# A change to a kernel

A Trainium2 kernel in raw Bass. Each change is traced through the code before it is run; then its result is given, and at the end why.

## The inputs

From the reference program:

~~~python
D_MODEL = 1024
BATCH = 1
SEQ = 1024
DEPTH = 1
DEC_BATCH = 8
DEC_SEQ = 16
PAST_LEN = 128
CHUNK = 64
WINDOW = 128
W_CHUNKS = WINDOW // CHUNK
HEAD_DIM = 64
N_HEADS = D_MODEL // HEAD_DIM
N_KV_HEADS = 4
GROUP = N_HEADS // N_KV_HEADS
Q_DIM = N_HEADS * HEAD_DIM
KV_DIM = N_KV_HEADS * HEAD_DIM
D_CONV = D_MODEL
CONV_W = 3
D_FF = ((8 * D_MODEL // 3 + 255) // 256) * 256
EPS = 1e-6
NEG_INF = -1e30
SCALE = HEAD_DIM ** -0.5
SPLITS = list(np.cumsum([D_CONV, D_CONV, D_CONV, Q_DIM, KV_DIM, KV_DIM, D_MODEL]))
IN_COLS = 3 * D_CONV + Q_DIM + 2 * KV_DIM + 2 * D_MODEL
kernel_name = "hybrid_shortconv_swa_sink_stream_step"
_drawn_inputs = setup_inputs
def setup_inputs(seed: int = 0) -> dict:
    key = jax.random.key(seed)
    ks = jax.random.split(key, 18)
    f32 = jnp.float32
    cache_len = min(WINDOW, PAST_LEN)
    nrm = lambda k, shape, s: jax.random.normal(k, shape, f32) * s
    return {
        "x_prompt": nrm(ks[0], (BATCH, SEQ, D_MODEL), 1.0),
        "x_sample": nrm(ks[1], (DEC_BATCH, DEC_SEQ, D_MODEL), 1.0),
        "state_conv": nrm(ks[2], (DEPTH, DEC_BATCH, CONV_W - 1, D_CONV), 1.0),
        "cache_k": nrm(ks[3], (DEPTH, DEC_BATCH, cache_len, N_KV_HEADS, HEAD_DIM), 1.0),
        "cache_v": nrm(ks[4], (DEPTH, DEC_BATCH, cache_len, N_KV_HEADS, HEAD_DIM), 1.0),
        "norm_mix_w": 1.0 + nrm(ks[5], (DEPTH, D_MODEL), 0.02),
        "w_in": nrm(ks[6], (DEPTH, D_MODEL, IN_COLS), D_MODEL ** -0.5),
        "conv_w": nrm(ks[7], (DEPTH, CONV_W, D_CONV), CONV_W ** -0.5),
        "q_norm_w": 1.0 + nrm(ks[8], (DEPTH, HEAD_DIM), 0.02),
        "k_norm_w": 1.0 + nrm(ks[9], (DEPTH, HEAD_DIM), 0.02),
        "sinks": nrm(ks[10], (DEPTH, N_HEADS), 0.5),
        "w_out": nrm(ks[11], (DEPTH, D_MODEL, D_MODEL), D_MODEL ** -0.5),
        "norm_ffn_w": 1.0 + nrm(ks[12], (DEPTH, D_MODEL), 0.02),
        "w_gate": nrm(ks[13], (DEPTH, D_MODEL, D_FF), D_MODEL ** -0.5),
        "w_up": nrm(ks[14], (DEPTH, D_MODEL, D_FF), D_MODEL ** -0.5),
        "w_down": nrm(ks[15], (DEPTH, D_FF, D_MODEL), D_FF ** -0.5),
    }
def setup_inputs(seed=0):
    import zlib
    import numpy as np
    out = dict(_drawn_inputs(seed))
    spreads = {}
    factors = {'q_norm_w': 8.0, 'sinks': 64.0, 'norm_ffn_w': 4.287}
    for name, (base, spread) in spreads.items():
        noise = np.random.default_rng([zlib.crc32(name.encode()), seed]).standard_normal(out[name].shape)
        drawn = base * np.exp(spread * noise) if base else spread * noise
        out[name] = __import__('jax').numpy.asarray(drawn.astype(out[name].dtype))
    for name, factor in factors.items():
        out[name] = (out[name] * factor).astype(out[name].dtype)
    return out
~~~

## The kernel

This version passes the check below. Parts that the changes do not touch are left out, as marked.

~~~python
from contextlib import ExitStack
import numpy as np
import concourse.bass as bass
from concourse import mybir
F32, F32R, BF16 = mybir.dt.float32, mybir.dt.float32r, mybir.dt.bfloat16
ALU = mybir.AluOpType
ACT = mybir.ActivationFunctionType
AX_X = mybir.AxisListType.X
P = 128
D = 1024
SEQ = 1024
DEC_B, DEC_T = 8, 16
TOK = SEQ + DEC_B * DEC_T
NT = TOK // P
NG = 3
G = TOK // NG
KT = D // P
HD = 64
NH, NKV = D // HD, 4
NV = NKV * HD
# ... lines 21 to 34 left out
Q_SLAB = 4
PAIR_SLAB = 12
OUT_SLAB = 52
FEAT = 2
Q_FEAT, PAIR_FEAT, OUT_FEAT = Q_SLAB - FEAT, PAIR_SLAB - FEAT, OUT_SLAB - FEAT
FFN_SLAB = 60
STEPS = 8
SLOTS = 3 * STEPS
PASSES = ((0, 0), (0, 1), (1, 0))
DU = 5
# ... lines 45 to 48 left out
HALF = (256, 320)
# ... lines 50 to 57 left out
BANK_OF_PROD = (0, 1, 2, 3, 1, 3, 2)
# ... lines 59 to 100 left out
def build(nc, io):
    ctx = ExitStack()
    with ctx:
# ... lines 104 to 119 left out
        ([O], [xn_f, wbc_f, raw_f0, raw_f1, ring_o]) = overlay(
            "o_space", KT * TOK * 4,
            [("O", [P, KT, TOK], F32)],
# ... lines 123 to 133 left out
        ([xn_p, scratch_p, wbc_p, ones_f, blockones], [sq_split], [Pb, PT, q_lo, k_lo, ksmp], [act0], [S_f, ring_s, p1_f]) = overlay(
            "act0_space", act_bytes,
            [("xn_p", [P, 2, D], F32), ("scratch_p", [P, D], F32), ("wbc_p", [P, D], F32), ("ones_f", [P, P], F32), ("blockones", [P, P], F32R)],
            [("sq_split", [P, 2, 2, G], F32R)],
# ... lines 138 to 141 left out
        ([A, U, S, k_full, halves], [act1], [ring_a, u3_f]) = overlay(
            "act1_space", act_bytes,
            [("branch", [P, 2, TOK], F32), ("u", [P, UW], F32), ("gate", [P, 2, G], F32), ("k_full", [P, 2 * P], F32),
# ... lines 145 to 162 left out
        ident = sb("ident", [P, P])
# ... lines 164 to 166 left out
        stT = sb("stT", [P, DEC_B, 2, KT])
        cwT = sb("cwT", [P, 3, KT])
# ... lines 169 to 177 left out
        kr = A[:, 0, :].rearrange("p (r g) -> p r g", r=NG)
        kout = A[:, 1, 0:4 * P].rearrange("p (t c) -> p t c", t=2)
        rows_st, rows_cw = A[:, 1, 4 * P:5 * P], A[0:24, 1, 5 * P:6 * P]
        tout = U[0:2 + 2 * DEC_B, 0:D]
        banks = ctx.enter_context(nc.psum_tensor("banks", [P, 8, 512], F32))
        scores = banks[:, 3:5, :].rearrange("p b (h k) -> p (b h) k", k=2 * P)
        const_in = sem("const_in")
        x_in = [sem(f"x_in{t}") for t in range(NT)]
        raw_in = [sem("raw_in0"), sem("raw_in1")]
        cache_in = [sem("cache_in0"), sem("cache_in1")]
# ... lines 188 to 194 left out
        bank_free = [sem(f"bank_free{g}") for g in range(NG)]
        smallT, small_done = sem("smallT"), sem("small_done")
        v_ready, v_half_used, v_done = sem("v_ready"), sem("v_half_used"), sem("v_done")
        h_sq, h_lo_sq = sem("head_sq"), sem("head_sq_lo")
        h_ms, h_sd, h_rs = sem("head_ms"), sem("head_sd"), sem("head_rs")
        kt_ready, kout_done = sem("kt_ready"), sem("kout_done")
# ... lines 201 to 220 left out
        kstore_out = sem("kstore_out")
        w_in = io["w_in"][0].rearrange("(k p) c -> p k c", p=P)
        w_q = io["w_in"][0][:, Q_OFF:Q_OFF + D].rearrange("(k p) (a s j d) -> p k a s j d", p=P, a=2, s=2, j=4)
        w_gate = io["w_gate"][0].rearrange("(k p) c -> p k c", p=P)
        w_up = io["w_up"][0].rearrange("(k p) c -> p k c", p=P)
        w_out = io["w_out"][0].rearrange("(k p) n -> p k n", p=P)
        w_down = io["w_down"][0].rearrange("(k p) n -> p k n", p=P)
        xp = io["x_prompt"][0].rearrange("(t p) d -> t p d", p=P)
        xsm = io["x_sample"].rearrange("b t d -> (b t) d")
        yp = io["y_prompt"][0].rearrange("(t p) d -> t p d", p=P)
        ysm = io["y_sample"].rearrange("b t d -> (b t) d")
        cache_k = io["cache_k"][0].rearrange("b n h d -> b n (h d)")
        cache_v = io["cache_v"][0].rearrange("b n h d -> b n (h d)")
# ... lines 234 to 261 left out
        def mix_block(i, which):
# ... lines 263 to 265 left out
            bank, col = (2 * odd + h, 0) if t0 != t1 else (h, HD * odd)
            return banks[:, base + bank, :].rearrange("p (k c) -> p k c", k=4)[:, :, col:col + w]
# ... lines 268 to 272 left out
        def _(sp):
            def load(slab, halves_of):
                if not (isinstance(slab.n, int) and slab.n < 2):
                    sp.wait_ge(w_lo, slab.n - 1)
                for dst, src in halves_of:
                    sp.dma_start(dst, src).then_inc(raw_in[slab.slot], 16)
            def cols(slab, w, c0):
                dst = raw[slab.slot][:, :].rearrange("p (k c) -> p k c", k=KT)
                load(slab, [(dst[:, h:h + 4, :], w[:, h:h + 4, bass.ds(c0, P)]) for h in (0, 4)])
            def x_tile(t):
                sp.dma_start(X[:, t, :], xp[t] if t < NT - 1 else xsm).then_inc(x_in[t], 16)
# ... lines 284 to 288 left out
            sp.dma_start(wbc_p[:, :], io["norm_mix_w"][0].partition_broadcast(P)).then_inc(wbc_in, 16)
# ... lines 290 to 293 left out
                x_tile(t)
            cols(Slab(2), w_in, K_OFF)
            cols(Slab(3), w_in, K_OFF + P)
            with sp.Fori(0, 2) as i:
                for j in range(4):
                    slab = Slab(Q_SLAB + j, 4, i)
                    dst = raw[slab.slot][:, :].rearrange("p (k s c) -> p k s c", k=KT, s=2)
                    load(slab, [(dst[:, :, h, :], w_q[:, :, bass.ds(i, 1), h, j, :].rearrange("p k a d -> p k (a d)"))
                                for h in range(2)])
            def pair_loads(i):
                for jj in range(2):
                    for c, off in enumerate((H_OFF, C_OFF, B_OFF, GC_OFF)):
                        cols(Slab(PAIR_SLAB + 4 * jj + c, 10, i), w_in, off + (2 * i + jj) * P)
                for jj in range(2):
                    cols(Slab(PAIR_SLAB + 8 + jj, 10, i), w_in, GA_OFF + (2 * i + jj) * P)
            with sp.Fori(0, 2) as i:
                pair_loads(i)
            with sp.Fori(2, 4) as i:
                pair_loads(i)
            def rows(slab, w, k0, hf):
                load(slab, [(raw[slab.slot][:, k * 512:(k + 1) * 512],
# ... lines 315 to 321 stand in the diff
            for c in range(4):
                for hf in range(2):
                    rows(Slab(OUT_SLAB + 2 * c + hf), w_out, 2 * c, hf)
            sp.wait_ge(m_lo, 4)
            sp.dma_start(wbc_f[:, :], io["norm_ffn_w"][0].partition_broadcast(P)).then_inc(wbc_in, 16)
            def raw_is_free(r):
                if r >= 2:
                    sp.wait_ge(f_lo, SLOT0[r - 1])
            def load_pair(p, c, m):
                r = pair_unit(p, c, m)
                raw_is_free(r)
                w = (w_gate, w_up)[m]
                for k in range(0, KT, 2):
                    dst = raw_f[r % 2][:, k * FC:(k + 2) * FC].rearrange("p (k c) -> p k c", k=2)
                    sp.dma_start(dst, w[:, k:k + 2, c * FC:(c + 1) * FC]).then_inc(f_raw[r % 2], 16)
            def load_down(p, c):
                r = down_unit(p, c)
                raw_is_free(r)
                for hf in range(2):
                    for k in range(2):
                        at = k * D + hf * 512
                        sp.dma_start(raw_f[r % 2][:, at:at + 512], w_down[:, 2 * c + k, hf * 512:(hf + 1) * 512])\
                            .then_inc(f_raw[r % 2], 16)
            def store_rows(p):
                row0 = ROW0[down_unit(p, NCH - 1)]
                for hf in range(2):
                    for n, t in enumerate(PASS_TILES[p]):
                        sp.wait_ge(y_free, row0 + len(PASS_TILES[p]) * hf + n + 1)
                        dst = yp[t] if t < NT - 1 else ysm
                        sp.dma_start(dst[:, hf * 512:(hf + 1) * 512], X[:, t, hf * 512:(hf + 1) * 512]).then_inc(y_out, 16)
# ... lines 352 to 361 left out
            sp.wait_ge(y_out, 16 * 2 * NT)
        @block.gpsimd
        def _(gp):
            gp.memset(ident[:, :], 0.0).then_inc(consts_made, 1)
            gp.wait_ge(consts_made, 1)
            gp.affine_select(out=ident[:, :], in_=ident[:, :], compare_op=ALU.not_equal, fill=1.0, base=0,
# ... lines 368 to 392 left out
            gp.dma_start(rows_st, io["state_conv"][0].rearrange("b r (j c) -> (b r j) c", c=P)).then_inc(const_in, 16)
            gp.dma_start(rows_cw, io["conv_w"][0].rearrange("w (j c) -> (w j) c", c=P)).then_inc(const_in, 16)
            for s in range(2):
                gp.dma_start(qnw[HD * s:HD * (s + 1), :], io["q_norm_w"].rearrange("a d -> d a")).then_inc(const_in, 16)
                gp.dma_start(knw[HD * s:HD * (s + 1), :], io["k_norm_w"].rearrange("a d -> d a")).then_inc(const_in, 16)
            gp.dma_start(sinkb[:, :], io["sinks"][0].partition_broadcast(P)).then_inc(const_in, 16)
            sink_rows = io["sinks"][0].rearrange("(a r) -> r a", a=2)
            for r in range(8):
                gp.dma_start(sinkS[DEC_T * r:DEC_T * (r + 1), :], sink_rows[r].partition_broadcast(DEC_T),
                             allow_slow_non_contiguous=True).then_inc(const_in, 16)
# ... lines 403 to 440 left out
            gp.dma_start(io["new_v_prompt"][0, 0].rearrange("n h d -> n (h d)"), V[:, NT - 1, :]).then_inc(small_out, 16)
            gp.dma_start(io["new_v_sample"][0].rearrange("b n h d -> (b n) (h d)"), V[:, NT, :]).then_inc(small_out, 16)
            def stage_q(i, t):
                par, q = t % 2, STEPS * i + t
# ... lines 445 to 448 left out
                q_t = O[:, 4 * i:4 * i + 4, t * P:(t + 1) * P]
                gp.tensor_copy(q_hi[:, par, :, :], q_t)
                q_s = O[:, 4 * i:4 * i + 4, SEQ + t * DEC_T:SEQ + (t + 1) * DEC_T]
                for s in range(2):
                    own = ones2[:, s:s + 1].broadcast_to([P, 4 * DEC_T]).rearrange("p (h c) -> p h c", h=4)
                    gp.tensor_tensor(qs[:, par, s, :, :], q_s, own, ALU.mult)
            def stage_k(i, t):
                par, q = t % 2, STEPS * i + t
                for dst in (k_hi[:, par, :], k_full[:, :]):
                    ins = gp.tensor_tensor(dst, kT[:, i, t * P:(t + 2) * P], qnw[:, :].broadcast_to([P, 2 * P]), ALU.mult)
# ... lines 459 to 463 left out
            def stage_low_v(i, t):
                par, q = t % 2, STEPS * i + t
                for b in range(0, 4, 2):
                    ins = gp.tensor_tensor(q_lo[:, b:b + 2, :], O[:, 4 * i + b:4 * i + b + 2, t * P:(t + 1) * P],
                                           q_hi[:, par, b:b + 2, :].bitcast(F32), ALU.subtract)
                ins.then_inc(qk_staged, 1)
                if t == 0:
                    if i:
                        gp.wait_ge(s3_done, SLOTS * i)
                    gp.tensor_tensor(ksmp[:, :], kT[:, i, SEQ + P:SEQ + 2 * P], qnw[:, :].broadcast_to([P, P]), ALU.mult)
# ... lines 474 to 479 left out
            for i in range(2):
                for j in range(4):
                    slab = Slab(Q_SLAB + j + 1, 4, i)
                    gp.wait_ge(w_hi, slab.n + 1)
                    for g in range(NG):
# ... lines 485 to 490 left out
                        head_low((3 * j + g) % 2, 3 * (Q_FEAT + 4 * i + j) + g)
                        if (i, j, g) == (1, 2, 2):
                            for gg in range(NG):
                                gp.wait_ge(bank_free[gg], Q_FEAT + 4)
                            gp.wait_ge(pads_done, 3)
                            gp.wait_ge(const_in, 16 * 15)
# ... lines 497 to 502 left out
            for i in range(2):
                for t in range(STEPS):
                    split_lo_quarters(Slab(PAIR_SLAB + t + 1, 10, i))
                    if t + 1 < STEPS:
# ... lines 507 to 511 left out
            with gp.Fori(2, 4) as i:
# ... lines 513 to 515 left out
            gp.dma_start(io["new_conv_prompt"][0, 0], tout[0:2, :]).then_inc(small_out, 16)
            gp.dma_start(io["new_conv_sample"][0].rearrange("b r c -> (b r) c"), tout[2:2 + 2 * DEC_B, :])\
# ... lines 518 to 547 left out
        def _(act):
# ... lines 549 to 594 left out
            def head_squares(bank, w):
# ... lines 596 to 598 left out
                act.activation(S[:, bank[1], :], banks[:, bank[0], 0:G], ACT.Square)
                act.activation(sq_split[:, bank[1], 0, :], banks[:, bank[0], 0:G], ACT.Square).then_inc(h_sq, 1)
            def head_root(bank, w, f, scale, bias):
                act.wait_ge(h_ms, w + 1)
                if not isinstance(f, int) or f > 0:
                    act.wait_ge(bank_free[bank[0]], f)
                act.activation(kr[:, bank[0], :], banks[:, 5 + bank[1], 0:G], ACT.Sqrt, bias=bias, scale=scale).then_inc(h_sd, 1)
            def cache_loads(i, t):
                act.dma_start(ck[:, t % 2, :], cache_k[t][:, bass.ds(i * P, P)]).then_inc(cache_in[t % 2], 16)
                act.dma_start(cv[:, t % 2, :], cache_v[t][:, bass.ds(i * P, P)]).then_inc(cache_in[t % 2], 16)
            act.wait_ge(norm_lo, 2 * NT)
            cache_loads(0, 0)
            for w in range(6):
                head_squares((w % 3, w % 2), w)
                head_root((w % 3, w % 2), w, w // 3, 1.0 / HD, eps[:, :])
                if w == 2:
                    split_hi(Slab(4), "f", 0)
            with act.Fori(0, 2) as i:
                for j in range(4):
                    split_hi(Slab(Q_SLAB + j + 1, 4, i), "f", Q_FEAT + 4 * i + j - 1)
                    for g in range(NG):
# ... lines 620 to 629 stand in the diff
                for s in range(2):
                    own = slice(HD * s, HD * (s + 1))
                    for e in range(2):
                        half = slice(HD * e, HD * (e + 1))
                        if u < 2:
                            dst = O[half, bass.ds(4 * i + 2 * s + u, 1), t * P:(t + 1) * P].rearrange("p a q -> p (a q)")
                            src = banks[own, 7, e * P:(e + 1) * P]
                        else:
                            dst = O[half, bass.ds(4 * i + 2 * s, 2), SEQ + t * DEC_T:SEQ + (t + 1) * DEC_T]
                            src = banks[own, 7, HD * s:HD * (s + 1)].rearrange("p (b e q) -> p b e q", e=2, q=DEC_T)[:, :, e, :]
                        ins = act.activation(dst, src, ACT.Copy, scale=0.5)
                ins.then_inc(o_done, 1)
            def exps(i, t, u):
                z, par = SLOTS * i + 3 * t + u, t % 2
                p = Pb[:, (3 * t + u) % 2]
                n = 4 if u < 2 else 1
                act.wait_ge(soft_done, 5 * z + 2)
                for h in range(n):
                    act.activation(p[:, h, :], scores[:, h, :], ACT.Exp, bias=soft[:, 2, h:h + 1],
                                   accum_out=soft[:, 4, h:h + 1])
                act.wait_ge(soft_done, 5 * z + 3)
                act.activation(soft[:, 5, 0:n], soft[:, 3, 0:n], ACT.Exp).then_inc(exp_done, 1)
                act.wait_ge(soft_done, 5 * z + 5)
                for h in range(n):
                    ins = act.activation(p[:, h, :], p[:, h, :], ACT.Copy, scale=soft[:, 6, h:h + 1])
                ins.then_inc(p_ready, 1)
            def unit(i, c, g):
                f = PAIR_FEAT + 10 * i + c
                bank = banks[:, g, 0:G]
# ... lines 659 to 665 stand in the diff
                    e = 12 * i + (3 * jj if kind == 3 else 6 + 3 * jj) + g
                    act.wait_ge(gemm_ready, 3 * f + g + 1)
                    slot = (3 * jj + g) % 2
# ... lines 669 to 687 stand in the diff
                for g in range(NG):
                    unit(i, 9, g)
            def merged_hi(c):
                act.wait_ge(merged, 1 + (6 * (c + 1) if c != 1 else 24))
                if c == 1:
                    act.wait_ge(small_out, 64)
                if c >= 2:
                    slab_is_done(act, "d", 2 * (c - 2) + 1)
                act.activation(acts[c % 2][:, :, 0, :], O[:, 2 * c:2 * c + 2, :], ACT.Copy).then_inc(m_hi, 1)
            merged_hi(0)
            with act.Fori(2, 4) as i:
                for c in range(10):
                    split_hi(Slab(PAIR_SLAB + c + 1, 10, i), "f", PAIR_FEAT + 10 * i + c - 1)
                    for g in range(NG):
                        unit(i, c, g)
            for c in range(4):
                for hf in range(2):
                    n = 2 * c + hf
                    if n < 7:
                        split_hi(Slab(OUT_SLAB + n + 1), *(("d", n - 1) if n else ("f", OUT_FEAT - 1)))
# ... lines 708 to 813 left out
        def _(dve):
            def norm_scale(ph, t):
# ... lines 816 to 825 left out
                dve.scalar_tensor_tensor(out=xn[:, pos % 2, :], in0=X[:, t, :], scalar=rms[:, t:t + 1], in1=wbc[:, :],
                                         op0=ALU.mult, op1=ALU.mult).then_inc(xn_ready, 1)
            def norm_lo_part(t):
                for h in range(2):
                    idx = 2 * t + h
                    dve.wait_ge(norm_hi, idx + 1)
                    src = banks[:, norm_bank(t, h), :].rearrange("p (k c) -> p k c", k=4)
                    where = (slice(None), slice(4 * h, 4 * h + 4), slice(t * P, (t + 1) * P))
                    dve.tensor_tensor(xs[1][where], src, xs[0][where].bitcast(F32), ALU.subtract).then_inc(norm_lo, 1)
            dve.wait_ge(wbc_in, 16)
            norm_scale(0, 0)
            norm_scale(0, 1)
            for t in range(NT):
                norm_lo_part(t)
                if t + 2 < NT:
                    norm_scale(0, t + 2)
            dve.wait_ge(const_in, 16 * 15)
            def head_scale(bank, w, out, weight=None):
                dve.wait_ge(h_sd, w + 1)
                dve.reciprocal(kr[:, bank[0], :], kr[:, bank[0], :]).then_inc(h_rs, 1)
                dve.wait_ge(h_rs, w + 1)
                if weight is None:
                    ins = dve.tensor_tensor(out, banks[:, bank[0], 0:G], kr[:, bank[0], :], ALU.mult)
                else:
# ... lines 850 to 869 stand in the diff
                dve.tensor_scalar(ks[:, par, :], banks[:, 7, P:2 * P], qnw[:, :], None, ALU.mult).then_inc(s0_used, 1)
            def out_transposed(i, t, u):
                z = SLOTS * i + 3 * t + u
                dve.wait_ge(s2_done, z + 1)
                n = 4 * P if u < 2 else P
                dst = PT[:, :, :, :].rearrange("p k h q -> p k (h q)")[:, :, 0:n]
                dve.tensor_copy(dst, banks[:, 5:7, 0:n]).then_inc(pt_ready, 1)
            def softmax_bias(i, t, u):
                z, par = SLOTS * i + 3 * t + u, t % 2
                n = 4 if u < 2 else 1
                if u < 2:
                    sink = sinkb[:, bass.ds(8 * i, 8)].rearrange("p (s j) -> p s j", s=2)[:, :, 2 * u:2 * u + 2]
                    st = [soft[:, k, 0:4].rearrange("p (s j) -> p s j", s=2) for k in range(4)]
                else:
                    sink = sinkS[:, bass.ds(i, 1)]
                    st = [soft[:, k, 0:1] for k in range(4)]
                dve.wait_ge(s1_done, z + 1)
                dve.tensor_reduce(soft[:, 0, 0:n], scores[:, 0:n, :], AX_X, ALU.max, negate=True).then_inc(soft_done, 1)
                dve.wait_ge(soft_done, 5 * z + 1)
                dve.scalar_tensor_tensor(out=st[2], in0=sink, scalar=-1.0, in1=st[0], op0=ALU.mult, op1=ALU.min)\
                    .then_inc(soft_done, 1)
# ... lines 891 to 899 left out
            def u_parts(g):
                lo, hi = g * G, min((g + 1) * G, SEQ)
# ... lines 902 to 906 left out
            def conv(i, jj, g):
                lo, hi = u_parts(g)
                base = 18 * i + 3 * (3 * jj + g)
                dve.wait_ge(bank_free[g], PAIR_FEAT + 10 * i + 4 * jj + 2)
                for k in range(3):
                    w = cwT[:, k, bass.ds(2 * i + jj, 1)]
                    if k:
                        dve.wait_ge(conv_step, base + k)
                    parts = [(A[:, jj, lo:hi], U[:, lo + k:hi + k])]
                    if g == 2:
                        parts.append((sample_cols(A[:, jj, :]), sample_view(U, k)))
                    for y, src in parts:
                        if k == 0:
                            ins = dve.tensor_scalar(y, src, w, None, ALU.mult)
                        else:
                            ins = dve.scalar_tensor_tensor(out=y, in0=src, scalar=w, in1=y, op0=ALU.mult, op1=ALU.add)
                    ins.then_inc(conv_step, 1)
                if g == 2:
                    j = bass.ds(2 * i + jj, 1)
# ... lines 926 to 928 left out
            def unit(i, c, g):
                f = PAIR_FEAT + 10 * i + c
                bank = banks[:, g, 0:G]
                jj, kind = (c // 4, c % 4) if c < 8 else (c - 8, 4)
                a = A[:, jj, g * G:(g + 1) * G]
                if kind == 1:
                    lo, hi = u_parts(g)
                    if g == 0:
                        dve.tensor_copy(U[:, UP0:UW].rearrange("p (b c) -> p b c", b=DEC_B)[:, :, 0:2],
                                        stT[:, :, :, bass.ds(2 * i + jj, 1)].rearrange("p b r a -> p b (r a)"))
                    dve.wait_ge(gemm_ready, 3 * f + g + 1)
                    dve.wait_ge(bank_free[g], f)
                    ins = dve.tensor_tensor(U[:, 2 + lo:2 + hi], bank[:, 0:hi - lo], A[:, jj, lo:hi], ALU.mult)
                    if g == 2:
                        ins = dve.tensor_tensor(sample_view(U, 2),
                                                bank[:, hi - lo:G].rearrange("p (b c) -> p b c", b=DEC_B),
                                                sample_cols(A[:, jj, :]), ALU.mult)
                    ins.then_inc(bank_free[g], 1)
                elif kind == 2:
                    dve.wait_ge(gemm_ready, 3 * f + g + 1)
                    dve.wait_ge(conv_step, 18 * i + 9 * (jj + 1))
                    dve.tensor_tensor(a, bank, a, ALU.mult).then_inc(bank_free[g], 1)
                elif kind == 3:
                    dve.wait_ge(bank_free[g], f + 1)
                    dve.scalar_tensor_tensor(out=a, in0=S[:, (3 * jj + g) % 2, :], scalar=1.0, in1=a, op0=ALU.add,
                                             op1=ALU.mult).then_inc(sg_used, 1)
                elif kind == 4:
                    o = O[:, bass.ds(2 * i + jj, 1), g * G:(g + 1) * G].rearrange("p a c -> p (a c)")
                    e = 12 * i + 6 + 3 * jj + g
                    dve.wait_ge(bank_free[g], f + 1)
                    dve.wait_ge(o_done, SLOTS * min2(i))
                    dve.scalar_tensor_tensor(out=o, in0=S[:, (3 * jj + g) % 2, :], scalar=1.0, in1=o, op0=ALU.add,
                                             op1=ALU.mult).then_inc(sg_used, 1)
                    dve.wait_ge(sg_used, e + 1)
                    dve.tensor_tensor(o, o, a, ALU.add).then_inc(merged, 1)
            attention_on = [True]
            def min2(i):
# ... lines 966 to 976 stand in the diff
                            out_transposed(i, bt, bu)
                        if u == 2 and t + 1 < STEPS:
                            after_s0(i, t + 1)
                        denominator(i, t, u)
                        if 3 * t + u and bt % 4 == 1:
                            conv(i, bt // 4, bu)
                        unit(i, t, u)
                out_transposed(i, STEPS - 1, 2)
                for jj in range(2):
                    for g in range(NG):
                        unit(i, 8 + jj, g)
            attention_on[0] = False
            def merged_lo(c):
                dve.wait_ge(m_hi, c + 1)
                dve.tensor_tensor(acts[c % 2][:, :, 1, :], O[:, 2 * c:2 * c + 2, :],
                                  acts[c % 2][:, :, 0, :].bitcast(F32), ALU.subtract).then_inc(m_lo, 1)
            merged_lo(0)
            with dve.Fori(2, 4) as i:
                for c in range(10):
                    for g in range(NG):
# ... lines 997 to 1070 left out
            def pair(p, c, m):
# ... lines 1072 to 1095 left out
                for at, src, w in SECOND[p]:
                    ins = dve.tensor_tensor(g[:, 1, at:at + w], u3[:, src:src + w], g[:, 1, at:at + w], ALU.mult)
# ... lines 1098 to 1100 left out
                dve.tensor_tensor(g[:, 0, 0:nb], banks[:, 1, 0:nb], g[:, 0, 0:nb], ALU.mult).then_inc(c11_done, 1)
# ... lines 1102 to 1104 left out
                for at, src, w in SECOND[p]:
                    ins = dve.tensor_tensor(g[:, 0, at:at + w], tmp[:, src:src + w], g[:, 0, at:at + w], ALU.mult)
# ... lines 1107 to 1110 left out
                dve.tensor_tensor(g[:, 1, 0:nb], u2, g[:, 1, 0:nb], ALU.mult).then_inc(h_mul, 1)
# ... lines 1112 to 1175 left out
        def _(pe):
            def feature_unit(slot, free, g, hooks={}, bank=None):
                bank = g if bank is None else bank
                if free is not None:
                    pe.wait_ge(bank_free[bank], free)
                for kt in range(KT):
                    if kt in hooks:
                        hooks[kt]()
                    for n, (w, x) in enumerate(PASSES):
                        mm = pe.matmul(banks[:, bank, 0:G], ws[slot][w][:, kt * P:(kt + 1) * P],
                                       xs[x][:, kt, g * G:(g + 1) * G],
                                       start=(kt == 0 and n == 0), stop=(kt == KT - 1 and n == 2))
                mm.then_inc(gemm_ready, 1)
            def norm_transpose(t):
                pe.wait_ge(xn_ready, t + 1)
                for h in range(2):
# ... lines 1192 to 1194 left out
                    for k in range(4):
                        kt = 4 * h + k
                        mm = pe.transpose(banks[:, norm_bank(t, h), k * P:(k + 1) * P],
                                          xn_p[:, t % 2, kt * P:(kt + 1) * P], ident[:, :])
                    mm.then_inc(nT_done, 1)
            pe.wait_ge(consts_made, 11)
            def v_unit(t, half):
                for k in range(KT // 2):
                    for n, (w, x) in enumerate(PASSES):
                        mm = pe.matmul(banks[:, t % DU, 0:NV], xs[x][:, 4 * half + k, t * P:(t + 1) * P],
                                       ws[half][w][:, k * NV:(k + 1) * NV],
                                       start=(half == 0 and k == 0 and n == 0), stop=(half == 1 and k == 3 and n == 2))
                return mm
            def head_sums(parity, w):
# ... lines 1209 to 1211 left out
                else:
                    pe.wait_ge(h_sd, w - 1)
                for z in range(2):
                    mm = pe.matmul(banks[:, 5 + parity, 0:G], blockones[:, :], sq_split[:, parity, z, :], start=(z == 0),
                                   stop=(z == 1), skip_group_check=True)
                mm.then_inc(h_ms, 1)
            norm_transpose(0)
            norm_transpose(1)
            for t in range(NT):
                pe.wait_ge(norm_lo, 2 * (t + 1))
                if t >= DU:
                    pe.wait_ge(v_done, t - DU + 1)
                if t < 2:
                    pe.wait_ge(w_lo, 1)
                mm = v_unit(t, 0)
                if t < NT - V_LATE:
                    if t == 0:
                        pe.wait_ge(w_lo, 2)
                    v_unit(t, 1).then_inc(v_ready, 1)
                elif t == NT - 1:
                    mm.then_inc(v_half_used, 1)
                if t + 2 < NT:
# ... lines 1234 to 1239 stand in the diff
                    w = 3 * a + g
                    if a == 0:
                        pe.wait_ge(v_done, NT - 3 + g)
                    feature_unit(a, a or None, g, {7: lambda: head_sums((w - 1) % 2, w - 1)} if w else {})
            with pe.Fori(0, 2) as i:
                for j in range(4):
                    pe.wait_ge(w_lo, Q_SLAB + 4 * i + j + 1)
# ... lines 1247 to 1259 stand in the diff
            def s0(i, t):
                q, par = STEPS * i + t, t % 2
# ... lines 1262 to 1269 stand in the diff
                if 3 * t + u:
                    pe.wait_ge(exp_done, z)
                if u < 2:
                    pe.wait_ge(qk_staged, STEPS * i + t + 1)
                    for s in range(2):
                        own = slice(HD * s, HD * (s + 1))
                        if t:
                            edges = [a.rearrange("p h (c k) -> p h c k", k=HD)[:, :, 0:4:3, :]
                                     for a in (scores[:, 2 * s:2 * s + 2, :], mask[own, 1:3, :])]
                            pe.matmul(edges[0], halves[own, :], edges[1], start=True, stop=False, skip_group_check=True)
                        else:
                            for jj in range(2):
                                pe.matmul(scores[:, 2 * s + jj, :], halves[own, :], mask[own, 0, :], start=(jj == 0),
                                          stop=False, skip_group_check=True)
                    for jj in range(2):
                        b = 2 * u + jj
                        for n, (q_part, k_part) in enumerate(((q_hi[:, par, b, :], k_hi[:, par, :]),
                                                              (q_hi[:, par, b, :], k_lo[:, :]),
                                                              (q_lo[:, b, :], k_hi[:, par, :]))):
                            for s in range(2):
                                half = slice(HD * s, HD * (s + 1))
                                mm = pe.matmul(scores[:, 2 * s + jj, :], q_part[half], k_part[half],
                                               start=False, stop=(jj == 1 and n == 2), skip_group_check=True)
                else:
                    pe.wait_ge(s0_used, STEPS * i + t + 1)
                    pe.wait_ge(v_staged, STEPS * i + t + 1)
# ... lines 1296 to 1298 left out
                    for k, keys in enumerate((ks[:, par, :], ksmp[:, :])):
                        mm = pe.matmul(scores[:, 0, k * P:(k + 1) * P],
                                       qs[:, par, :, :, :].rearrange("p s h c -> p (s h c)"), keys,
                                       start=False, stop=(k == 1), skip_group_check=True)
                mm.then_inc(s1_done, 1)
            def s2(i, t, u):
                z = SLOTS * i + 3 * t + u
                pe.wait_ge(p_ready, z + 1)
                for k in range(2):
                    for h in range(4 if u < 2 else 1):
                        mm = pe.transpose(banks[:, 5 + k, h * P:(h + 1) * P], Pb[:, (3 * t + u) % 2, h, k * P:(k + 1) * P],
                                          ident[:, :])
                mm.then_inc(s2_done, 1)
            def s3(i, t, u, s0_before=None):
                z, par = SLOTS * i + 3 * t + u, t % 2
                pe.wait_ge(v_staged, STEPS * i + t + 1)
                pe.wait_ge(pt_ready, z + 1)
                if 3 * t + u:
                    pe.wait_ge(o_done, z)
                if s0_before is not None:
                    pe.wait_ge(s0_used, STEPS * i + s0_before + 1)
                if u < 2:
                    for k in range(2):
                        for s in range(2):
                            own = slice(HD * s, HD * (s + 1))
                            mm = pe.matmul(banks[own, 7, 0:2 * P], vst[:, par, k, own],
                                           PT[:, k, 2 * s:2 * s + 2, :].rearrange("p e q -> p (e q)"),
                                           start=(k == 0), stop=(k == 1))
                else:
                    for k, v in enumerate((cv[:, par, :], vsmp[:, :])):
                        mm = pe.matmul(banks[:, 7, 0:P], v, PT[:, k, 0, :], start=(k == 0), stop=(k == 1))
                mm.then_inc(s3_done, 1)
            pe.wait_ge(masks_done, 21)
            with pe.Fori(0, 2) as i:
                for t in range(STEPS):
                    f = PAIR_FEAT + 10 * i + t
                    for u in range(3):
# ... lines 1336 to 1341 stand in the diff
                                s0(i, 0)
                            if u == 2 and t + 1 < STEPS:
                                s0(i, t + 1)
                        if u == 0:
                            pe.wait_ge(w_lo, FEAT + f + 1)
                        feature_unit(t % 2, f, u, {4: middle})
                        if before is not None:
                            s0_before = t + 1 if u == 2 and t + 1 < STEPS else 0 if (t, u) == (0, 1) else None
                            s3(i, *before, s0_before)
                for jj in range(2):
                    f = PAIR_FEAT + 10 * i + 8 + jj
                    pe.wait_ge(w_lo, FEAT + f + 1)
                    for g in range(NG):
                        last = {0: lambda: s2(i, STEPS - 1, 2), 4: lambda: s3(i, STEPS - 1, 2)}
                        feature_unit(jj, f, g, last if jj == 0 and g == 0 else {})
            with pe.Fori(2, 4) as i:
                for c in range(10):
                    f = PAIR_FEAT + 10 * i + c
                    pe.wait_ge(w_lo, FEAT + f + 1)
                    for g in range(NG):
                        feature_unit(c % 2, f, g)
            pe.wait_ge(tail_step, 8)
            for h in range(2):
                pe.wait_ge(bank_free[h], OUT_FEAT)
                for k in range(4):
                    mm = pe.transpose(banks[0:2 + 2 * DEC_B, h, k * P:(k + 1) * P], tails[:, 4 * h + k, :], ident[:, :])
                mm.then_inc(tailsT, 1)
            def row_unit(bank, slot, act_slot, t):
                for k in range(2):
                    for n, (w, x) in enumerate(PASSES):
                        mm = pe.matmul(banks[:, bank, :], acts[act_slot][:, k, x, t * P:(t + 1) * P],
                                       ws[slot][w][:, k * 512:(k + 1) * 512],
                                       start=(k == 0 and n == 0), stop=(k == 1 and n == 2))
                mm.then_inc(d_ready, 1)
# ... lines 1376 to 1391 left out
            def mix_transposes(i):
# ... lines 1393 to 1397 left out
                for t in sorted({t0, t1}):
                    pe.wait_ge(xn_ready, NT + NORM_POS[t] + 1)
                    for h in range(2):
                        for k in range(4):
                            kt = 4 * h + k
                            mm = pe.transpose(banks[:, base + 2 * (t - t0) + h, k * P:(k + 1) * P],
                                              xn_f[:, NORM_POS[t] % 2, kt * P:(kt + 1) * P], ident[:, :])
                        mm.then_inc(tr_done, 1)
# ... lines 1406 to 1414 left out
            def product(p, q, n, j, start):
                pe.wait_ge(f_lo, n + 1)
                nb, bank = HALF[p], BANK_OF_PROD[j]
                for k in range(4):
                    for z, (w, x) in enumerate(PASSES):
                        mm = pe.matmul(banks[:, bank, 0:nb], ring(n)[:, w, k * P:(k + 1) * P],
                                       xc[x][:, X_OF_PROD[j], k, 0:nb], start=(start and k == 0 and z == 0),
                                       stop=(k == 3 and z == 2), skip_group_check=True)
                mm.then_inc(f_used, 1)
# ... lines 1424 to 1461 left out
            def down(p, c, between={}):
# ... lines 1463 to 1467 left out
                for hf in range(2):
                    pe.wait_ge(f_lo, SLOT0[r] + 2 * hf + 2)
                    for z, t in enumerate(tiles):
# ... lines 1471 to 1475 left out
                        for k in range(2):
                            for o, (w, x) in enumerate(PASSES):
                                rows = h_act[ci % 2][:, x, k, TILE_COL[t]:TILE_COL[t] + P]
                                mm = pe.matmul(banks[:, row_bank(n), :], rows, ring(SLOT0[r] + 2 * hf + k)[:, w, :],
                                               start=(k == 0 and o == 0), stop=(k == 1 and o == 2))
                        mm.then_inc(y_ready, 1)
# ... lines 1482 to 1496 left out
_OUTS = [("y_prompt", (1, SEQ, D)), ("y_sample", (DEC_B, DEC_T, D)), ("new_conv_prompt", (1, 1, 2, D)),
         ("new_k_prompt", (1, 1, P, NKV, HD)), ("new_v_prompt", (1, 1, P, NKV, HD)),
         ("new_conv_sample", (1, DEC_B, 2, D)), ("new_k_sample", (1, DEC_B, DEC_T, NKV, HD)),
         ("new_v_sample", (1, DEC_B, DEC_T, NKV, HD))]
def kernel(**inputs):
# ... lines 1502 to 1504 left out
    arrays, io = {}, {}
    for name in _INS:
        a = np.ascontiguousarray(inputs[name])
        arrays[f"in_{name}"] = a
        io[name] = nc.dram_tensor(f"in_{name}", a.shape, mybir.dt.from_np(a.dtype), kind="ExternalInput").ap()
    for name, shape in _OUTS:
        io[name] = nc.dram_tensor(f"out_{name}", shape, F32, kind="ExternalOutput").ap()
    build(nc, io)
    r = run_bass_kernel_spmd(nc, [arrays], core_ids=[0])
    return tuple(r.results[0][f"out_{name}"] for name, _ in _OUTS)
~~~

## The check

Each version is built for the chip and then run in the instruction-level simulator with its race detector on. The run must end, and the outputs must be finite and agree with the reference within bounds. A version can fail by a data race, a semaphore race, a deadlock, NaN or inf, wrong values, a read of memory that it has not written, or a refusal by the build. The simulator fills memory that was never written with NaN and refuses most reads of bytes that still belong to an earlier tile. The race detector takes semaphore waits and drains, with what follows from them, as order. Queue order serves between TensorE's matmuls and transposes, except in the row-tile case below; on another engine it does not order a compute instruction's write after an earlier compute instruction's read, whatever the distance. It also counts as data races, when nothing orders them, two engines on one PSUM bank and 32-partition quadrant, reads included; two matmuls from different row tiles of one tiling mode into one bank and quadrant; and two Pool instructions in which different Q7 cores both read or both write the same 16 partitions, the cores being counted from each operand's start partition. A wait on an engine's compute instruction covers its earlier compute instructions. Most reads of SBUF or PSUM bytes last written under another tensor's name are refused, padding included.

## Change 1, to the kernel above

~~~diff
--- before.py
+++ after.py
@@ -315,7 +315,7 @@
                              w[:, bass.ds(k0 + k, 1), hf * 512:(hf + 1) * 512].rearrange("p a c -> p (a c)"))
                             for k in range(2)])
             sp.wait_ge(o_done, 2 * SLOTS)
-            sp.wait_ge(cache_in[0], 32 * (STEPS + 1))
+            sp.wait_ge(cache_in[0], 32 * STEPS)
             sp.wait_ge(small_out, 32)
             for t in range(NT):
                 x_tile(t)
@@ -620,10 +620,6 @@
                         bank, w = (g, (3 * j + g) % 2), 3 * (Q_FEAT + 4 * i + j) + g
                         head_squares(bank, w)
                         head_root(bank, w, Q_FEAT + 4 * i + j, 1.0, eps64[:, :])
-            act.wait_ge(kout_done, 1)
-            act.dma_start(io["new_k_prompt"][0, 0].rearrange("n h d -> n (h d)"), kout[:, 0, :]).then_inc(kstore_out, 16)
-            act.dma_start(io["new_k_sample"][0].rearrange("b n h d -> (b n) (h d)"), kout[:, 1, :])\
-                .then_inc(kstore_out, 16)
             def out_attention(i, t, u):
                 z = SLOTS * i + 3 * t + u
                 act.wait_ge(s3_done, z + 1)
@@ -659,7 +655,8 @@
                 jj, kind = (c // 4, c % 4) if c < 8 else (c - 8, 4)
                 if kind == 0:
                     act.wait_ge(gemm_ready, 3 * f + g + 1)
-                    act.wait_ge(kstore_out, 32)
+                    if jj:
+                        act.wait_ge(kstore_out, 32)
                     act.wait_ge(merged, 6 * i + 1)
                     act.activation(A[:, jj, g * G:(g + 1) * G], bank, ACT.Copy).then_inc(bank_free[g], 1)
                 elif kind >= 3:
@@ -669,19 +666,26 @@
                     if c > 3 or g > 1:
                         act.wait_ge(sg_used, e - 1)
                     act.activation(S[:, slot, :], bank, ACT.Tanh, scale=0.5).then_inc(bank_free[g], 1)
-            with act.Fori(0, 2) as i:
+            for i in range(2):
                 for t in range(STEPS):
                     split_hi(Slab(PAIR_SLAB + t + 1, 10, i), "f", PAIR_FEAT + 10 * i + t - 1)
                     for u in range(3):
                         exps(i, t, u)
                         unit(i, t, u)
+                        if (i, t, u) == (0, 0, 0):
+                            act.wait_ge(kout_done, 1)
+                            act.dma_start(io["new_k_prompt"][0, 0].rearrange("n h d -> n (h d)"), kout[:, 0, :])\
+                                .then_inc(kstore_out, 16)
+                            act.dma_start(io["new_k_sample"][0].rearrange("b n h d -> (b n) (h d)"), kout[:, 1, :])\
+                                .then_inc(kstore_out, 16)
                         if 3 * t + u:
                             out_attention(i, *((t, u - 1) if u else (t - 1, 2)))
                         if u == 0 and t + 1 < STEPS:
                             cache_loads(i, t + 1)
                 split_hi(Slab(PAIR_SLAB + 9, 10, i), "f", PAIR_FEAT + 10 * i + 7)
                 out_attention(i, STEPS - 1, 2)
-                cache_loads(1, 0)
+                if i == 0:
+                    cache_loads(1, 0)
                 for g in range(NG):
                     unit(i, 8, g)
                 split_hi(Slab(PAIR_SLAB + 10, 10, i), "f", PAIR_FEAT + 10 * i + 8)
@@ -850,20 +854,17 @@
                     ins = dve.scalar_tensor_tensor(out=out, in0=banks[:, bank[0], 0:G], scalar=weight, in1=kr[:, bank[0], :],
                                                    op0=ALU.mult, op1=ALU.mult)
                 ins.then_inc(bank_free[bank[0]], 1)
+            dve.wait_ge(smallT, 2)
+            dve.tensor_copy(stT[:, :, :, :].rearrange("p b r j -> p (b r j)"), banks[:, 7, 0:P]).then_inc(small_done, 1)
+            dve.tensor_scalar(cwT[:, :, :].rearrange("p w j -> p (w j)"), banks[:, 7, P:P + 24], 0.5, None, ALU.mult)\
+                .then_inc(small_done, 1)
             for w in range(6):
                 a, g = divmod(w, 3)
                 head_scale((g, w % 2), w, kT[:, a, P + g * G:P + (g + 1) * G], knw[:, :])
-            with dve.Fori(0, 2) as i:
-                for j in range(4):
-                    for g in range(NG):
-                        bank, w = (g, (3 * j + g) % 2), 3 * (Q_FEAT + 4 * i + j) + g
-                        head_scale(bank, w, O[:, bass.ds(4 * i + j, 1), g * G:(g + 1) * G].rearrange("p a c -> p (a c)"))
-            dve.wait_ge(smallT, 2)
-            dve.tensor_copy(stT[:, :, :, :].rearrange("p b r j -> p (b r j)"), banks[:, 5, 0:P]).then_inc(small_done, 1)
-            dve.tensor_scalar(cwT[:, :, :].rearrange("p w j -> p (w j)"), banks[:, 5, P:P + 24], 0.5, None, ALU.mult)\
-                .then_inc(small_done, 1)
-            dve.wait_ge(kt_ready, 1)
-            dve.tensor_copy(kout[:, :, :].rearrange("p t c -> p (t c)"), banks[:, 7, :]).then_inc(kout_done, 1)
+            def query_scale(i, j, g):
+                head_scale((g, (3 * j + g) % 2), 3 * (Q_FEAT + 4 * i + j) + g, O[:, 4 * i + j, g * G:(g + 1) * G])
+            for n in range(8 * NG - 1):
+                query_scale(n // 12, n // 3 % 4, n % 3)
             def after_s0(i, t):
                 q, par = STEPS * i + t, t % 2
                 dve.wait_ge(s0_done, q + 1)
@@ -966,11 +967,15 @@
                 return i + 1 if attention_on[0] else 2
             dve.wait_ge(small_done, 2)
             dve.memset(U[:, 0:2], 0.0).then_inc(merged, 1)
-            with dve.Fori(0, 2) as i:
+            for i in range(2):
                 for t in range(STEPS):
                     for u in range(3):
                         softmax_bias(i, t, u)
                         if 3 * t + u == 0:
+                            if i == 0:
+                                query_scale(1, 3, 2)
+                                dve.wait_ge(kt_ready, 1)
+                                dve.tensor_copy(kout[:, :, :].rearrange("p t c -> p (t c)"), banks[:, 5, :]).then_inc(kout_done, 1)
                             after_s0(i, 0)
                         if 3 * t + u:
                             bt, bu = (t, u - 1) if u else (t - 1, 2)
@@ -1234,6 +1239,9 @@
                     norm_transpose(t + 2)
             for t in range(NT - V_LATE, NT):
                 v_unit(t, 1).then_inc(v_ready, 1)
+            pe.wait_ge(const_in, 16 * 15)
+            pe.transpose(banks[:, 7, 0:P], rows_st, ident[:, :]).then_inc(smallT, 1)
+            pe.transpose(banks[:, 7, P:P + 24], rows_cw, ident[0:24, 0:24]).then_inc(smallT, 1)
             for a in range(2):
                 pe.wait_ge(w_lo, 3 + a)
                 for g in range(NG):
@@ -1247,13 +1255,10 @@
                     for g in range(NG):
                         w = 3 * (Q_FEAT + 4 * i + j) + g - 1
                         feature_unit(j % 2, Q_FEAT + 4 * i + j, g, {7: lambda: head_sums((3 * j + g + 1) % 2, w)})
-            pe.wait_ge(const_in, 16 * 15)
             pe.wait_ge(h_sd, 3 * PAIR_FEAT - 1)
-            pe.transpose(banks[:, 5, 0:P], rows_st, ident[:, :]).then_inc(smallT, 1)
-            pe.transpose(banks[:, 5, P:P + 24], rows_cw, ident[0:24, 0:24]).then_inc(smallT, 1)
             for t in range(2):
                 for a in range(2):
-                    mm = pe.transpose(banks[:, 7, (2 * t + a) * P:(2 * t + a + 1) * P],
+                    mm = pe.transpose(banks[:, 5, (2 * t + a) * P:(2 * t + a + 1) * P],
                                       kT[:, a, (NT - 1 + t) * P:(NT + t) * P], ident[:, :])
             mm.then_inc(kt_ready, 1)
             head_sums(1, 3 * PAIR_FEAT - 1)
@@ -1262,8 +1267,6 @@
                 pe.wait_ge(cache_in[par], 32 * (4 * i + t // 2 + 1))
                 if t:
                     pe.wait_ge(o_done, SLOTS * i + 3 * (t - 1) + 1)
-                else:
-                    pe.wait_ge(kout_done, 1)
                 pe.transpose(banks[:, 7, P:2 * P], ck[:, par, :], ident[:, :]).then_inc(s0_done, 1)
             def s1(i, t, u):
                 z, par = SLOTS * i + 3 * t + u, t % 2
@@ -1336,6 +1339,9 @@
                         before = None if 3 * t + u == 0 else ((t, u - 1) if u else (t - 1, 2))
                         s1(i, t, u)
                         def middle():
+                            if (t, u) == (0, 1):
+                                pe.wait_ge(kout_done, 1)
+                                pe.wait_ge(h_sd, 3 * PAIR_FEAT)
                             if before is not None:
                                 s2(i, *before)
                             elif u == 0:
~~~

### Trace

1. The hunks in order.
   - SP waits for `cache_in[0]` at 32*8 instead of 32*9.
   - The two `kout` stores leave ACT's pre-loop code.
   - ACT kind 0 waits on `kstore_out` only if `jj`.
   - ACT's attention loop becomes a Python range. The stores go after `unit(0,0,0)`, and `cache_loads(1,0)` runs only for i=0.
   - DVE's small copies move ahead of the key heads and read bank 7. 23 of the 24 query scales are unrolled, and the `kout` copy leaves the pre-loop code.
   - DVE's loop is unrolled. `query_scale(1,3,2)` and the `kout` copy (bank 5) go after `softmax_bias(0,0,0)`.
   - PE's small transposes go to bank 7 after the V units, and its `kout` transposes go to bank 5.
   - `s0` loses its `kout_done` wait. `middle` at (0,1) waits for `kout_done` 1 and `h_sd` 30.

2. Cache counts. Parity 0 receives (0,0), then t=2,4,6, then (1,0), then t=2,4,6, which is 8 calls of 32 = 256. SP's wait for `32 * STEPS` = 256 is met exactly. The old count of 9 included the duplicate (1,0) at the end of i=1. `s0(1,0)` needs 32*5 = 160, and the (1,0) load is the fifth. The counts match.

3. Small transposes, operands. `rows_st` and `rows_cw` arrive by gp DMAs counted in `const_in`: 2 + 4 + 1 + 8 = 15 DMAs. PE waits for 16*15, the full total, so the rows have landed. They occupy A[:,1,512:768], while `kr` is A[:,0,:] and `kout` is A[:,1,0:512], so nothing printed overwrites them first. Could the earlier wait hang? gp issues these DMAs ahead of its query loop, and DVE already needed them before its first key scale. All V units are issued before the new PE wait. gp lines 368 to 392 are left out; nothing printed ties them to a later PE instruction.

4. Bank 7 before and after. V units use banks 0 to 4. `norm_bank` is left out, so bank 7 may have held norm transposes. PE has waited for `norm_lo` 18 at t=8, and each DVE `norm_lo` waited for `norm_hi`, so both readers are finished. DVE waits for `smallT` 2, both transposes, before reading. The next printed PE write of bank 7 is `s0(0,0)`, columns 128 to 255, and its `kout_done` wait is gone. Does anything order it after DVE's small reads? Those reads precede all DVE `head_scale` calls. PE waits for `bank_free[0]` at 10 in the (0,0,0) feature unit before `middle`, and a wait on a DVE instruction covers earlier ones. The bank is free.

5. `kout` in bank 5. Four transposes fill 4*128 = 512 fp32 columns, exactly 2 KiB. The last head sum in bank 5 has parity 0, w=28; w=29 has (9+2)%2 = 1 and uses bank 6. PE waits for `h_sd` at 3*10-1 = 29, so ACT's root of w=28 has read bank 5. `head_sums(1, 29)` writes bank 6 while DVE may read bank 5, which are different banks. The next writer of bank 5 is `s2(0,0,0)`, in `middle` of (0,1). It follows `kout_done` 1 (DVE's read of bank 5) and `h_sd` 30 (ACT's read of bank 6). Both banks are handed over in order.

6. The deferred scale. `range(8*3-1)` ends at n=22, which is (1,3,1), and the deferred call is (1,3,2), w=29. Every (i,j,g) is scaled once. DVE's bank 2 read is protected because PE's (0,0,2) unit needs `bank_free[2]` 10, incremented by that call.

7. `kr` against the branch, now that `kstore_out` is not waited for with jj=0. ACT `unit(0,0,0)` writes A[:,0,0:384] = `kr[:,0,:]` after `merged` >= 1. DVE's memset follows scales (1,3,0) and (1,3,1), so slots 0 and 1 are released. Slot 2, columns 768 to 1151, is read by the deferred scale, which comes after that memset. Does ACT `unit(0,0,2)` overwrite it early? It waits for `gemm_ready` 3*10+3 = 33. That PE unit waited for `bank_free[2]` 10, whose increment sits on the deferred multiply that reads `kr`. The chain is complete.

8. `kout` lifetime. DVE writes it before `kout_done`; ACT waits for that before both DMAs. The first overwrite of A[:,1] is kind 0 at c=4, jj=1, which waits for `kstore_out` 32. Both DMAs increment by 16, so only their full sum satisfies it. DVE's `conv` and products on jj=1 follow c=4.

9. Deadlock hunt at (0,0,0).
   - DVE's `softmax_bias` needs `s1_done` 1. PE's s1 needs `qk_staged` 1.
   - gp's printed wait before staging is `bank_free` at Q_FEAT+4 = 6, reached by the i=0 scales. gp lines 445 to 448 and 497 to 502 are left out, and no printed gp wait asks for the deferred increment.
   - The deferred scale needs `h_sd` 30. ACT's root of w=29 needs `h_ms` 30, which PE issues before its attention loop, and `bank_free[2]` 9, from (1,2,2). ACT does this before `exps`.
   - The `kout` copy needs `kt_ready`, already issued. `after_s0` needs `s0_done` 1, from PE's (0,0) middle, which has no `kout_done` wait.
   - ACT's `exps` needs `soft_done` 5 from the denominator, after all of these. ACT's `kout_done` wait comes later still.
   - PE at (0,1) first needs `exp_done` 1, then `kout_done`. No cycle appears.

10. Late consumers of O[:,7,768:1152]. Does gp read it for i=1 before the deferred write? The i=0 stagings read slots 0 to 3. gp's low-v step for (1,0) waits for `s3_done` 24, and earlier s1 rounds, from (0,0,2) on, need `exp_done` counts that stem from DVE work after the deferred scale. The exact wait in `stage_q` is among the left-out lines; the printed ones show no early read.

11. `sq_split` shares space with `Pb`. ACT's first `Pb` write waits for `soft_done` 2, after s1(0,0,0), which PE issued after `head_sums(1,29)`. ACT also waited for `h_ms` 30 itself. The last reader is done.

12. Unrolled loops with integers. `bass.ds(0 * P, P)` was already used through `cache_loads(0, 0)`, and gp used `Slab(..., 10, i)` with integer i. `min2` returns an integer. PE still has a register i; its (0,1) wait repeats at i=1 with constants already met. The new PSUM reads are on DVE and stores leave from SBUF, as the Trainium skill's PSUM page requires.

13. Weighing. No count, bank or lifetime fails in the printed lines. The riskiest new access is the read of `kr[:,2,:]` and bank 2 after `merged` has been released; `pe.wait_ge(bank_free[bank], free)` at 10 closes it. The remaining doubt is an unseen gp wait that might need the deferred increment. The forecast is a pass.

Verdict before the run: it passes the check (chance of passing: 84 in 100).

### Result

The version passed the check. It also gave the right result on a Trainium2 chip.

## Why change 1 passed

A near version deadlocked:

~~~text
DeadlockException: Deadlock detected!
simulate(): machine quiescent with 22 timeline(s) still parked — deadlock:
  The program has branches, so an instruction said to be still to come may never run.
  Core 0: SP is stuck at I-423 (EventSemaphore, just before kernel.py:283): cache_in0 (Sem112) is 256 and must be >= 288. Everything found on this core that adds to it ha
~~~

From that version to this one:

~~~diff
--- before.py
+++ after.py
@@ -316,5 +316,5 @@
                             for k in range(2)])
             sp.wait_ge(o_done, 2 * SLOTS)
-            sp.wait_ge(cache_in[0], 32 * (STEPS + 1))
+            sp.wait_ge(cache_in[0], 32 * STEPS)
             sp.wait_ge(small_out, 32)
             for t in range(NT):
~~~

The easiest place to break was a count. ACT's attention loop now has `if i == 0:` before `cache_loads(1, 0)`, so the redundant load at the end of i=1 is gone. Parity 0 gets the load before the loop, t=2, 4, 6 for i=0, then (1,0), then t=2, 4, 6 for i=1. That is 8 calls of two DMAs at 16 each, 256 in all. `sp.wait_ge(cache_in[0], 32 * STEPS)` asks for exactly 256, so it still waits for every load of that parity.

The near version kept `32 * (STEPS + 1)`, which is 288. Its message says `cache_in0` is 256 and must be >= 288, with SP stuck. This is the only line that differs. The rule comes from code and message: a wait above the total of all increments never ends.

The moved work also holds. Slot 2 of `kr` and bank 2 are read by `query_scale(1, 3, 2)` after `merged` is 1. ACT's overwrite of that slot needs `gemm_ready` 33, and PE's unit for it first needs `bank_free[2]` 10, which that scale's multiply supplies. Before `s2` rewrites banks 5 and 6, PE waits for `kout_done` 1 and `h_sd` 30.

The trace in hindsight. The forecast was right. Step 2 decided it: 8 calls of 32 give 256, against the old 9 with "the duplicate (1,0)". The near version's message prints the same 256 and 288. Steps 3, 9 and 10 rested partly on left-out gp lines. In step 10 the `s3_done` 24 wait stands after the `q_lo` reads of O in `stage_low_v`, so it does not itself guard them; the wait in `stage_q` is not printed. The pass settles for the checker the doubts about a gp wait that needs the deferred increment and about an early gp read of the last query slice. For the chip, one right result is reported; it does not prove each ordering.

To carry over. When a loop is unrolled and a redundant DMA becomes conditional, recount every increment of its semaphore over the whole run and compare the total with each wait on it, including final waits on other engines.
